# A change to a kernel

A Trainium2 kernel in raw Bass. Each change is traced through the code before it is run; then its result is given, and at the end why.

## The inputs

From the reference program:

~~~python
D_MODEL = 1024
BATCH = 1
SEQ = 512
DEPTH = 1
DEC_BATCH = 8
DEC_SEQ = 4
PAST_LEN = 4096
PAGE_SIZE = 128
MLA_HEADS = 8
QK_NOPE = 64
QK_ROPE = 32
V_HEAD = 64
Q_LORA = 256
KV_LORA = 128
FOX_HEADS = 8
FOX_HEAD_DIM = 64
FOX_W = FOX_HEADS * FOX_HEAD_DIM
MIX_WIDTH = MLA_HEADS * V_HEAD + FOX_W
IN_SIZES = (Q_LORA, KV_LORA, QK_ROPE, FOX_W, FOX_W, FOX_W, FOX_HEADS)
N_IN = sum(IN_SIZES)
IN_SPLITS = tuple(int(v) for v in np.cumsum(IN_SIZES)[:-1])
N_GROUPS = 4
EXPERTS_PER_GROUP = 8
TOP_K = 2
D_EXPERT = 256
Q_BLOCK = 128
ROPE_THETA = 10000.0
EPS = 1e-6
NEG = -1e30
MLA_SCALE = (QK_NOPE + QK_ROPE) ** -0.5
FOX_SCALE = FOX_HEAD_DIM ** -0.5
kernel_name = "hymba_mla_fox_hier_moe_step"
~~~

The reference program's inputs, by name, type and shape:

~~~text
x_prompt: float32 [1, 512, 1024]
x_sample: float32 [8, 4, 1024]
cache_mla_latent: float32 [320, 1, 128, 128]
cache_mla_krope: float32 [320, 1, 128, 32]
cache_fox_k: float32 [320, 1, 128, 8, 64]
cache_fox_v: float32 [320, 1, 128, 8, 64]
cache_fox_logf: float32 [320, 1, 128, 8]
page_table: int32 [8, 32]
c_prompt: float32 [1, 1024]
c_sample: float32 [8, 1024]
w_ada: float32 [1, 1024, 6144]
b_ada: float32 [1, 6144]
g_pre_mix: float32 [1, 1024]
g_post_mix: float32 [1, 1024]
g_pre_ffn: float32 [1, 1024]
g_post_ffn: float32 [1, 1024]
w_in: float32 [1, 1024, 1960]
b_forget: float32 [1, 8]
g_q_lora: float32 [1, 256]
g_kv_lora: float32 [1, 128]
w_uq: float32 [1, 256, 8, 96]
w_uk: float32 [1, 8, 128, 64]
w_uv: float32 [1, 8, 128, 64]
w_o: float32 [1, 1024, 1024]
w_group_router: float32 [1, 1024, 4]
b_group_router: float32 [1, 4]
w_expert_router: float32 [1, 1024, 4, 8]
b_expert_router: float32 [1, 4, 8]
w_gate: float32 [1, 4, 8, 1024, 256]
w_up: float32 [1, 4, 8, 1024, 256]
w_down: float32 [1, 4, 8, 256, 1024]
~~~

## The kernel

This version passes the check below. Parts that the changes do not touch are left out, as marked.

~~~python
from contextlib import ExitStack
import numpy as np
import concourse.bass as bass
from concourse import mybir
F32 = mybir.dt.float32
I32 = mybir.dt.int32
U32 = mybir.dt.uint32
ALU = mybir.AluOpType
ACT = mybir.ActivationFunctionType
AX = mybir.AxisListType
P = 128
D = 1024
KD = D // P
SEQ, NB, NS = 512, 8, 4
RS = NB * NS
PT = SEQ // P
NT = PT + 1
TOK = SEQ + RS
H = 8
QL, KL, R, NOPE, VH, FD = 256, 128, 32, 64, 64, 64
FW = H * FD
PAST, PAGE = 4096, 128
NJ = PAST // P
CJ = 4
NC = NJ // CJ
# ... lines 26 to 35 stand in the diff
FOX_SCALE = FD ** -0.5
HQ = H * NS
CIN = QL + KL + R + H
def side_by_side(tab):
    at, where, parts = 0, {}, []
    for name, a in tab.items():
        where[name] = (at, a.shape[1])
        at += a.shape[1]
        parts.append(a.astype(np.float32))
    return np.concatenate(parts, axis=1), where
def constants():
    p = np.arange(P)
    tab = {}
# ... lines 49 to 59 left out
    half = R // 2
# ... lines 61 to 75 left out
    m[:HQ] = np.tile(np.where(np.arange(NS)[None, :] <= (np.arange(HQ) % NS)[:, None], 0.0, NEG), (1, 2))
    tab["mask_new"] = m
    m = np.zeros((P, P))
    m[0] = 1
    tab["sel_prompt"] = m
    m = np.zeros((P, RS))
    m[1:1 + NB] = np.arange(NB)[:, None] == r[None, :] // NS
    tab["sel_sample"] = m
    tab["quarter"] = (p % QPP)[:, None]
    tab["first8"] = np.tile(8.0 - np.arange(8), (P, 1))
    return side_by_side(tab)
# ... lines 87 to 99 stand in the diff
        self.at = {n: i for i, n in enumerate(names)}
        self.per = [(len(names) + 1) // 2, len(names) // 2]
    def bank(self, name):
        return self.at[name] % 2
    def before(self, name, b):
        i = self.at[name]
        return b * self.per[i % 2] + i // 2
LOOP_UNITS = ([("k", j) for j in range(CJ)] + ["lf"] + [("k", j) for j in range(CJ, NJ)]
              + [("kr", 0)] + [("lat", c) for c in range(3)] + ["qr", ("lat", 3), "fqk", ("kr", 1), ("lat", 4), "cv"]
# ... lines 109 to 115 stand in the diff
        used = [0]
        def region(n):
            used[0] += n
            return ctx.enter_context(nc.sbuf_tensor(f"region{used[0]}", [P, n], F32))
        def sb(n, at=None):
            r, off = at or (region(n), 0)
            return r[:, off:off + n]
        def plus(at, n):
            return at[0], at[1] + n
        def split(v, **k):
            (key, n), = k.items()
            return v.rearrange(f"p (a {key}) -> p a {key}", **k)
        s = {}
        def sem(name):
            if name not in s:
                s[name] = ctx.enter_context(nc.semaphore(name))
            return s[name]
        def bank(i, n=512):
            return ps[:, 512 * i:512 * i + n]
        ctab = sb(cst.shape[1])
        C = {k: ctab[:, at:at + n] for k, (at, n) in where.items()}
# ... lines 137 to 139 left out
        HT0 = (region(KD * TOK), 0)
# ... lines 141 to 143 left out
        ZF0 = (region(NT * 3 * FW), 0)
# ... lines 145 to 149 left out
        krT4 = sb(SEQ)
# ... lines 151 to 167 left out
        SCR = (region(52900 - used[0]), 0)
# ... lines 169 to 226 left out
        wo = split(sb(KD * D, SCR), b=D)
        gb = sb(D, plus(SCR, 8192))
        gbs = sb(D, plus(SCR, 9216))
        yt = [sb(D, plus(SCR, 10240)), sb(D, plus(SCR, 11264))]
        xn2 = [sb(D, plus(SCR, 12288)), sb(D, plus(SCR, 13312))]
        wr = split(sb(KD * 36, plus(SCR, 14336)), b=36)
        rt0 = plus(SCR, 14336 + 288)
        lg = split(sb(NT * 36, rt0), b=36)
        rtmp = [sb(NT * 8, plus(rt0, 340 + 40 * i)) for i in range(8)]
        EW = plus(SCR, 15400)
# ... lines 237 to 267 stand in the diff
        def zdst(i, t):
            r = rows[t]
            return zc[0:r, t, :] if i == 0 else zf[0:r, t, (i - 1) * 512:i * 512]
        @block.sync
        def _(sp):
            sp.dma_start(ctab, cst).then_inc(sem("const_in"), 16)
            sp.dma_start(c9[0:1, :], a["c_prompt"]).then_inc(sem("c_in"), 16)
            sp.dma_start(c9[1:1 + NB, :], a["c_sample"]).then_inc(sem("c_in"), 16)
            w_ada = a["w_ada"][0].rearrange("(k p) n -> p k n", p=P)
            for n in range(12):
# ... lines 278 to 280 left out
                if n == 0:
                    sp.dma_start(b9[0:9, :], a["b_ada"].broadcast_to([9, 6 * D])).then_inc(sem("g_in"), 16)
                    for i, nme in enumerate(names):
                        sp.dma_start(g9[0:9, i, :], a[nme].broadcast_to([9, D])).then_inc(sem("g_in"), 16)
                    for ap, nme in ((gq, "g_q_lora"), (gkv, "g_kv_lora"), (bfg, "b_forget"), (brt[:, 0:NG], "b_group_router")):
                        sp.dma_start(ap, a[nme].broadcast_to([P, ap.shape[1]])).then_inc(sem("vec_in"), 16)
                    sp.dma_start(brt[:, NG:36], a["b_expert_router"].rearrange("l g e -> l (g e)").broadcast_to([P, 32])).then_inc(sem("vec_in"), 16)
# ... lines 288 to 292 left out
            for i in range(4):
                n = 12 + i
                sp.wait_ge(sem("ring_used"), n - 2)
                if i == 0:
                    sp.dma_start(ring[0][:, :, 0:head], w_in[:, :, 0:head]).then_inc(sem("ring0"), 16)
                    sp.dma_start(ring[0][:, :, head:CIN], w_in[:, :, head + 3 * FW:head + 3 * FW + H]).then_inc(sem("ring0"), 16)
# ... lines 299 to 304 stand in the diff
            sp.dma_start(wuv[:, :, :], a["w_uv"][0].rearrange("h c v -> c h v")).then_inc(sem("wu_in"), 16)
            sp.wait_ge(sem("z_d"), 10)
            sp.wait_ge(sem("z_a"), 10)
            for k, (nme, c0) in enumerate((("fk", FW), ("fv", 2 * FW))):
# ... lines 309 to 316 left out
            with sp.Fori(0, NB) as b:
                sp.wait_ge(sem("pv_done0"), b)
                sp.wait_ge(sem("pv_done1"), b)
                sp.dma_start(vnew[0:NS, :], o["s_fv"][bass.ds(b, 1), 0].rearrange("b s h d -> (b s) (h d)")).then_inc(sem("new_in"), 16)
# ... lines 321 to 331 stand in the diff
            sp.dma_start(x[:, 0:PT, :], a["x_prompt"][0].rearrange("(t p) n -> p t n", p=P)).then_inc(sem("rows_in"), 16)
            sp.wait_ge(sem("x_zeroed"), 2)
# ... lines 334 to 339 left out
            def load_expert(e, q, done):
                for src, dst in ((wg, wgu[q][:, :, 0:F]), (wu, wgu[q][:, :, F:2 * F]), (wd, wdn[q][:, :, :])):
# ... lines 342 to 351 stand in the diff
            with sp.Fori(1, EXP // 4) as i:
                for q in range(4):
# ... lines 354 to 372 stand in the diff
            sp.dma_start(o["y_prompt"][0].rearrange("(t p) n -> p t n", p=P), x[:, 0:PT, :]).then_inc(sem("y_out"), 16)
            sp.dma_start(o["y_sample"].rearrange("b s n -> (b s) n"), x[0:RS, PT, :]).then_inc(sem("y_out"), 16)
            sp.wait_ge(sem("y_out"), 32)
# ... lines 376 to 381 stand in the diff
                pool.dma_start(ptab[g:P - QPP + g + 1:QPP, :], a["page_table"].rearrange("b g -> g b"),
                               allow_slow_non_contiguous=True).then_inc(sem("pt_in"), 16)
# ... lines 384 to 387 left out
            pool.tensor_scalar(basef, basef, float(QPP), C["quarter"], ALU.mult, ALU.add).then_inc(sem("idx"), 1)
            pool.wait_ge(sem("idx"), 2)
            q_idx = idx[:, 0:NB].bitcast(U32)
            pool.tensor_copy(q_idx, basef).then_inc(sem("idx"), 1)
            c_idx = idx[:, NB:NB * (NC + 1)].bitcast(U32)
            for c in range(NC):
                pool.tensor_scalar(c_idx[:, c * NB:(c + 1) * NB], basef, float(NC), float(c), ALU.mult, ALU.add).then_inc(sem("idx"), 1)
# ... lines 395 to 404 left out
            def gather(dst, rows_, index, done):
                pool.indirect_dma_start(out=dst, out_offset=None, in_=rows_,
                                        in_offset=bass.IndirectOffsetOnAxis(ap=index, axis=0)).then_inc(done, 16)
# ... lines 408 to 410 left out
            for b in range(NB):
# ... lines 412 to 414 left out
                gather(flat(lfb), lf_rows, q_idx[:, b:b + 1], sem("lf_in"))
                for n in range(2 * NC):
                    if n == 4:
                        if b:
                            pool.wait_ge(sem("pv_done1"), b)
                        gather(flat(lat), lat_rows, q_idx[:, b:b + 1], sem("lat_in"))
                        gather(krb, kr_rows, q_idx[:, b:b + 1], sem("lat_in"))
                    m = 2 * NC * b + n - 4
                    if m >= 0:
                        mb, mn_ = m // (2 * NC), m % (2 * NC)
                        if mn_ < NC:
                            last = ("k", mn_ * CJ + CJ - 1)
                            pool.wait_ge(sem(f"t_ready{U.bank(last)}"), U.before(last, mb) + 1)
# ... lines 428 to 430 left out
                    gather(flat(slot[n % 4]), fk_rows if n < NC else fv_rows,
                           c_idx[:, c * NB + b:c * NB + b + 1], sem(f"slot{n % 4}"))
            pool.wait_ge(sem("mixT_d"), PT)
# ... lines 434 to 480 stand in the diff
            act.activation(cs9[0:9, :], c9[0:9, :], ACT.Silu).then_inc(sem("cs"), 1)
            def norm_stats(v):
                for t in range(NT):
                    if t:
                        act.wait_ge(sem("sq"), NT * v + t)
                    act.activation(ps[:, 0:D], x[:, t, :], ACT.Square, accum_out=st[:, t:t + 1]).then_inc(sem("sq"), 1)
# ... lines 487 to 494 left out
            def hbank(t):
                return ps[:, 2048 + (t % 2) * 1024:2048 + (t % 2) * 1024 + 1024]
# ... lines 497 to 500 left out
            for n in range(0, 20, 2):
# ... lines 502 to 506 left out
                act.activation(d, bank(n % 4)[0:rows[t], 0:d.shape[1]], ACT.Copy).then_inc(sem("z_a"), 1)
# ... lines 508 to 522 left out
            with act.Fori(0, NB) as b:
# ... lines 524 to 564 left out
                for j in range(0, NJ, 2):
# ... lines 566 to 569 left out
                    if j == 12:
                        act.activation(fqk_h[:, :, 0:FD], zf[:, 0:PT, bass.ds(b * FD, FD)], ACT.Copy, scale=FOX_SCALE).then_inc(sem("p_staged"), 1)
                        act.activation(fqk_h[:, :, FD:2 * FD], zf[:, 0:PT, bass.ds(b * FD + FW, FD)], ACT.Copy).then_inc(sem("p_staged"), 1)
                    if j == 16:
                        act.activation(qr_h[:, :, :], qr[:, 0:PT, bass.ds(b * R, R)], ACT.Copy).then_inc(sem("p_staged"), 1)
# ... lines 575 to 577 left out
                act.activation(fqTa[0:FD, :], tb[0:FD, :], ACT.Copy).then_inc(sem("fq"), 1)
                act.activation(fkTa[0:FD, :], tb[FD:2 * FD, :], ACT.Copy).then_inc(*took("fqk"))
                lat_copy(4)
                tb = take("cv")
                act.activation(cv[:, :, :], split(tb[:, 0:PT * VH], b=VH), ACT.Copy).then_inc(*took("cv"))
# ... lines 583 to 602 left out
            for t in range(PT):
                act.wait_ge(sem("mixT_ps"), 2 * t + 1)
                act.activation(hT[:, 0:4, t * P:(t + 1) * P], split(bank(2 * (t % 2)), b=P), ACT.Copy).then_inc(sem("mixT_a"), 1)
            for t in range(NT):
# ... lines 607 to 610 left out
                act.activation(yt[1][0:r, :], ps[0:r, (t % 2) * 1024:(t % 2) * 1024 + 1024], ACT.Square,
# ... lines 612 to 615 left out
            act.wait_ge(sem("mixed"), NT)
            norm_stats(1)
# ... lines 618 to 663 stand in the diff
                act.wait_ge(sem("ysum"), t + 1)
                act.activation(pair[t % 2][0][0:r, :], ysum[t % 2][0:r, :], ACT.Square, accum_out=st[0:r, 30 + t:31 + t]).then_inc(sem("row_sq"), 1)
# ... lines 666 to 668 left out
        def _(pe):
            def mm(out, l, r, start=True, stop=True):
                return pe.matmul(out, l, r, start=start, stop=stop, skip_group_check=True)
            def tr(out, in_):
                return pe.transpose(out, in_, ident[0:in_.shape[0], 0:in_.shape[0]])
# ... lines 674 to 692 left out
            def hbank(t):
                return ps[:, 2048 + (t % 2) * 1024:2048 + (t % 2) * 1024 + 1024]
# ... lines 695 to 1061 left out
            for t in range(NT):
                r = rows[t]
                if t >= 2:
                    pe.wait_ge(sem("h2_a"), t - 1)
                    pe.wait_ge(sem("h2_d"), t - 1)
# ... lines 1067 to 1069 left out
            pe.wait_ge(sem("routing"), 1)
            pe.wait_ge(sem("h2_a"), NT)
            pe.wait_ge(sem("h2_d"), NT)
            cnt_ps = split(bank(3)[:, 0:(NT + 1) * EXP], b=EXP)
            for t in range(NT + 1):
                for u in range(min(t + 1, NT)):
                    w = C["negtri"][:, 0:P] if u == t else C["negtri"][:, P:2 * P]
                    l = mm(cnt_ps[:, t, :], w, both[:, u, :], u == 0, u == min(t, NT - 1))
            l.then_inc(sem("cnt_ps"), 1)
            pe.wait_ge(sem("routing"), 2)
            tr(bank(2)[:, 0:P], over).then_inc(sem("over_ps"), 1)
            pe.wait_ge(sem("routing"), 3)
# ... lines 1082 to 1108 stand in the diff
            def step_down(n, q):
                pe.wait_ge(sem("a_taken"), n + 1)
                if not (isinstance(n, int) and n == 0):
                    pe.wait_ge(sem("y_taken"), n)
                down(q).then_inc(sem("down"), 1)
            def step(i, q, first=False, last=False):
# ... lines 1115 to 1126 stand in the diff
                step(0, q, first=q == 0)
            with pe.Fori(1, EXP // 4 - 1) as i:
                for q in range(4):
                    step(i, q)
            for q in range(4):
# ... lines 1132 to 1151 stand in the diff
            gate_rows(1)
        @block.vector
        def _(dve):
            link = [0]
            def then(ins):
                link[0] += 1
                ins.then_inc(sem("dve_chain"), 1)
                dve.wait_ge(sem("dve_chain"), link[0])
            tt, ts, cp, stt = dve.tensor_tensor, dve.tensor_scalar, dve.tensor_copy, dve.scalar_tensor_tensor
            dve.wait_ge(sem("csT_ps"), 1)
            cp(csT[:, :, :], split(bank(4, KD * 16), b=16)[:, :, 0:9]).then_inc(sem("csT"), 1)
            dve.wait_ge(sem("g_in"), 80)
            for n in range(12):
                dve.wait_ge(sem("ring_used"), n + 1)
                tt(mod[0:9, n * 512:(n + 1) * 512], bank(6 + n % 2)[0:9, :], b9[0:9, n * 512:(n + 1) * 512], ALU.add).then_inc(sem("mod_taken"), 1)
            dve.wait_ge(sem("mod_taken"), 12)
            for v in range(2):
                m = mod[0:9, (3 * v + 1) * D:(3 * v + 2) * D]
                stt(m, m, 1.0, g9[0:9, 2 * v, :], ALU.add, ALU.mult).then_inc(sem("mod_rows"), 1)
                tt(G[0:9, v * D:(v + 1) * D], mod[0:9, (3 * v + 2) * D:(3 * v + 3) * D], g9[0:9, 2 * v + 1, :], ALU.mult).then_inc(sem("G_rows"), 1)
# ... lines 1172 to 1174 left out
            def hbank(t):
                return ps[:, 2048 + (t % 2) * 1024:2048 + (t % 2) * 1024 + 1024]
            def norm_modulate(v, xb):
                dve.wait_ge(sem("sq"), NT * v + NT)
                ts(st[:, 0:NT], st[:, 0:NT], 1.0 / D, EPS, ALU.mult, ALU.add).then_inc(sem("ms"), 1)
# ... lines 1180 to 1183 left out
                for t in range(NT + 1):
                    if t < NT:
                        if t >= 2:
                            dve.wait_ge(sem("xn_used"), NT * v + t - 1)
                        ts(xb[t % 2], x[:, t, :], st[:, 5 + t:6 + t], None, ALU.mult).then_inc(sem("xn"), 1)
                    if t >= 1:
                        m = t - 1
                        dve.wait_ge(sem("xn_used"), NT * v + m + 1)
                        if m < PT:
                            for k in range(KD // 2, KD):
                                ts(hT[:, k, m * P:(m + 1) * P], hbank(m)[:, k * P:(k + 1) * P], modT[:, 16 * v + 8 + k, 0:1],
                                   modT[:, 16 * v + k, 0:1], ALU.mult, ALU.add).then_inc(sem(f"hT_d{v}"), 1)
# ... lines 1196 to 1235 left out
            for t in range(NT):
                then(stt(zc[:, t, 0:QL], zc[:, t, 0:QL], st[:, 10 + t:11 + t], gq, ALU.mult, ALU.mult))
                ins = stt(ckvn[:, t, :], zc[:, t, QL:QL + KL], st[:, 15 + t:16 + t], gkv, ALU.mult, ALU.mult)
# ... lines 1239 to 1306 left out
            with dve.Fori(0, NB) as b:
# ... lines 1308 to 1445 left out
                ts(Osb[:, 0:P], bank(6)[:, 0:P], rin[:, 0:1], None, ALU.mult).then_inc(sem("osb"), 1)
                ts(Osb[:, P:2 * P], bank(6)[:, P:2 * P], rin[:, 1:2], None, ALU.mult).then_inc(sem("osb"), 1)
                p_out(7)
                tb = take("of")
                for p in range(4):
                    for h2 in range(2):
                        at = HQ * p + (2 * p + h2) * NS
                        ins = cp(mixTs[64 * h2:64 * h2 + 64, p, bass.ds(b * NS, NS)], tb[64 * h2:64 * h2 + 64, at:at + NS])
                        if (p, h2) != (3, 1):
                            nxt(ins)
                ins.then_inc(*took("of"))
                tb = take("om")
                cp(olT[:, :, bass.ds(b * NS, NS)], split(tb[:, 0:HQ], b=NS)).then_inc(*took("om"))
# ... lines 1459 to 1463 left out
            cp(hT[:, 0:4, SEQ:TOK], split(bank(7)[:, 0:4 * RS], b=RS)).then_inc(sem("mixTs"), 1)
            cp(hT[:, 4:8, SEQ:TOK], mixTs[:, :, :]).then_inc(sem("mixTs"), 1)
# ... lines 1466 to 1468 left out
            def gates(v):
                dve.wait_ge(sem("gb_ps"), v + 1)
                cp(gb, ps[:, 2048:3072]).then_inc(sem("gb"), 1)
                cp(gbs[0:RS, :], ps[0:RS, 3072:4096]).then_inc(sem("gb"), 1)
# ... lines 1473 to 1475 left out
            for t in range(NT):
                r = rows[t]
                g = gb if t < PT else gbs
                dve.wait_ge(sem("row_sq"), t + 1)
                ts(st[0:r, 20 + t:21 + t], st[0:r, 20 + t:21 + t], 1.0 / D, EPS, ALU.mult, ALU.add).then_inc(sem("row_ms"), 1)
                dve.wait_ge(sem("row_rt"), t + 1)
                then(dve.reciprocal(st[0:r, 25 + t:26 + t], st[0:r, 20 + t:21 + t]))
                then(stt(yt[0][0:r, :], ps[0:r, (t % 2) * 1024:(t % 2) * 1024 + 1024], st[0:r, 25 + t:26 + t], g[0:r, :], ALU.mult, ALU.mult))
                tt(x[0:r, t, :], x[0:r, t, :], yt[0][0:r, :], ALU.add).then_inc(sem("x1_done"), 1)
            dve.wait_ge(sem("x1_done"), NT)
# ... lines 1486 to 1494 stand in the diff
            then(cp(lg[0:RS, PT, :], bank(1)[0:RS, PT * 36:NT * 36]))
            then(tt(lg[:, :, :], lg[:, :, :], brt.unsqueeze(1).broadcast_to([P, NT, 36]), ALU.add))
            v5 = rtmp[0][:, 0:NT]
            ge = split(rtmp[1][:, 0:NT * NG], b=NG)
            then(dve.tensor_reduce(v5, lg[:, :, 0:NG], AX.X, ALU.max))
            tt(ge, lg[:, :, 0:NG], v5.unsqueeze(2).broadcast_to([P, NT, NG]), ALU.subtract).then_inc(sem("router_d"), 1)
            dve.wait_ge(sem("router_a"), 1)
            gw = rtmp[0][:, 5:10]
            then(dve.tensor_reduce(v5, ge, AX.X, ALU.add))
# ... lines 1504 to 1524 left out
            tt(es, es, v5.unsqueeze(2).broadcast_to([P, NT, NE]), ALU.subtract).then_inc(sem("router_d"), 1)
# ... lines 1526 to 1538 left out
            dve.wait_ge(sem("const2_in"), 16)
            for j, hot in enumerate((hot1, hot2)):
                c4 = pick[j].rearrange("p t (g e) -> p t g e", g=NG)
                for g in range(NG):
                    then(tt(c4[:, :, g, :], hot, hotg[:, :, g:g + 1].broadcast_to([P, NT, NE]), ALU.mult))
                then(dve.memset(pick[j][32:64, PT, :], 0.0))
                then(dve.memset(pick[j][64:128, PT, :], 0.0))
            tt(both[:, :, :], pick[0][:, :, :], pick[1][:, :, :], ALU.add).then_inc(sem("routing"), 1)
            dve.wait_ge(sem("cnt_ps"), 1)
# ... lines 1548 to 1618 stand in the diff
            for t in range(NT):
                r = rows[t]
                g = gb if t < PT else gbs
                dve.wait_ge(sem(f"pair_in{t % 2}"), 32 * (t // 2 + 1))
                if t >= 2:
                    dve.wait_ge(sem("y_done"), t - 1)
                then(ts(ysum[t % 2][0:r, :], pair[t % 2][0][0:r, :], wsel[0:r, 0, t:t + 1], None, ALU.mult))
                stt(ysum[t % 2][0:r, :], pair[t % 2][1][0:r, :], wsel[0:r, 1, t:t + 1], ysum[t % 2][0:r, :], ALU.mult, ALU.add).then_inc(sem("ysum"), 1)
                dve.wait_ge(sem("row_sq"), NT + t + 1)
                ts(st[0:r, 30 + t:31 + t], st[0:r, 30 + t:31 + t], 1.0 / D, EPS, ALU.mult, ALU.add).then_inc(sem("row_ms"), 1)
# ... lines 1629 to 1633 left out
                tt(x[0:r, t, :], x[0:r, t, :], yt[0][0:r, :], ALU.add).then_inc(sem("y_done"), 1)
# ... lines 1635 to 1645 left out
def kernel(**inputs):
    import numpy as _np
    import concourse.bacc as _bacc
    from concourse import mybir as _mybir
    from concourse.bass_utils import run_bass_kernel_spmd as _run
    nc = _bacc.Bacc("TRN2", target_bir_lowering=False, num_devices=1)
    arrays, ins, outs = {}, {}, {}
    for name in _INS:
        arr = _np.ascontiguousarray(inputs[name])
        arrays[f"in_{name}_dram"] = arr
        ins[name] = nc.dram_tensor(f"in_{name}_dram", arr.shape, _mybir.dt.from_np(arr.dtype), kind="ExternalInput").ap()
    table, where = constants()
    arrays["constants_dram"] = table
# ... lines 1659 to 1670 stand in the diff
~~~

## The check

Each version is built for the chip and then run in the instruction-level simulator with its race detector on. The run must end, and the outputs must be finite and agree with the reference within bounds. A version can fail by a data race, a semaphore race, a deadlock, NaN or inf, wrong values, a read of memory that it has not written, or a refusal by the build. The simulator fills memory that was never written with NaN and refuses most reads of bytes that still belong to an earlier tile.

## Change 1, to the kernel above

~~~diff
--- before.py
+++ after.py
@@ -26,10 +26,11 @@
 QPP = PAGE // NJ
 NG, NE, F = 4, 8, 256
 EXP = NG * NE
-CAP = P
-KB = -(-TOK // CAP)
-NCOL = EXP * KB
-OVER = 2 * TOK // CAP
+CAP = 64
+OB = 128
+KB = 1 - (CAP - TOK) // OB
+OVER = 2 * TOK // (CAP + 1)
+YROWS = EXP * CAP + OVER * OB
 EPS = 1e-6
 NEG = -1e30
 MLA_SCALE = (NOPE + R) ** -0.5
@@ -87,13 +88,9 @@
 def moe_constants():
     p = np.arange(P)
     tab = {}
-    tab["token"] = np.arange(NT)[None, :] * P + p[:, None]
     tab["first_row"] = np.tile(CAP * np.arange(EXP), (P, 1))
-    tab["first_block"] = np.tile(KB * np.arange(EXP), (P, 1))
-    k, e = 1 + p // EXP, p % EXP
-    tab["over_block"] = (KB * e + k)[:, None]
-    tab["over_expert"] = e[:, None]
-    tab["zeros"] = np.zeros((P, NCOL))
+    tab["over_expert"] = (p % EXP)[:, None]
+    tab["ranks"] = np.tile(OVER - np.arange(OVER), (P, 1))
     return side_by_side(tab)
 class Units:
     def __init__(self, names):
@@ -109,7 +106,7 @@
               + [("lat", c) for c in range(5, 8)] + [("pt", 0), ("pf", 0), ("pf", 1), ("po", 0), ("pt", 1), ("po", 1), ("pt", 2)]
               + [("po", 2), ("pt", 3), ("pm", 0), ("pm", 1), "pn"]
               + [(kind, i + (kind == "pt")) for i in range(3, 7) for kind in ("po", "pt")] + [("po", 7), "of", "om"])
-def layer(nc, a, o, cst, where, h2_rows, block_rows, y_rows, cst2, where2):
+def layer(nc, a, o, cst, where, hs_rows, y_rows, cst2, where2):
     U = Units(LOOP_UNITS)
     with ExitStack() as ctx:
         ps = ctx.enter_context(nc.psum_tensor("ps", [P, 4096], F32))
@@ -237,31 +234,30 @@
         wgu = [split(sb(KD * 2 * F, at), b=2 * F) for at in (ZF0, QA0, SCR, plus(SCR, 6144))]
         wdn = [split(sb(2 * D, at), b=D) for at in (plus(ZF0, 4096), EW, plus(SCR, 4096), plus(SCR, 10240))]
         hg = [sb(D, plus(EW, 2048)), sb(D, plus(EW, 3072))]
-        act_s, act_u = sb(F, plus(EW, 4096)), sb(F, plus(EW, 4352))
-        actT = split(sb(2 * P, plus(EW, 4608)), b=P)
-        hgT = split(sb(KD * P, HT0), b=P)
-        ysb = [sb(D, plus(HT0, D)), sb(D, plus(HT0, 2 * D))]
+        gu_s, act_s = sb(F, plus(EW, 4096)), split(sb(2 * CAP, plus(EW, 4352)), b=CAP)
+        actT = split(sb(2 * CAP, plus(EW, 4480)), b=CAP)
+        hgT = split(sb(KD * CAP, HT0), b=CAP)
+        ysb = [sb(512, plus(HT0, D)), sb(512, plus(HT0, D + 512))]
+        h2r = [sb(D, plus(ZF0, 6144)), hg[0], hg[1], xn2[0], xn2[1]]
+        zero = sb(512, plus(SCR, 20480))
         pair = [[sb(D, plus(ZF0, D * (2 * q + j))) for j in range(2)] for q in range(2)]
         ysum = [sb(D, plus(ZF0, 4 * D)), sb(D, plus(ZF0, 5 * D))]
         qflat = qr.rearrange("p t n -> p (t n)")
         pick = [split(qflat[:, 160 * j:160 * j + 160], b=EXP) for j in range(2)]
         both, place, yplace, scr32 = [split(qflat[:, 160 * j:160 * j + 160], b=EXP) for j in range(2, 6)]
-        tabf = qflat[:, 960:960 + NCOL]
-        tabi = qflat[:, 960 + NCOL:960 + 2 * NCOL].bitcast(U32)
         moe_tab = ncumT[:, 0:cst2.shape[1]]
         C2 = {k: moe_tab[:, at:at + n] for k, (at, n) in where2.items()}
-        placef = split(krT4[:, 0:4 * NT], b=NT)
-        placei = split(krT4[:, 20:20 + 4 * NT], b=NT).bitcast(U32)
+        placef = split(krT4[:, 0:2 * NT], b=NT)
+        placei = split(krT4[:, 20:20 + 2 * NT], b=NT).bitcast(U32)
         wsel = split(krT4[:, 40:40 + 2 * NT], b=NT)
         over = krT4[:, 64:64 + P]
-        overT, rank, osel = krT4[:, 304:304 + P], krT4[:, 193:194], krT4[:, 280:280 + 2 * OVER]
+        overT, rank, osel = krT4[:, 304:304 + P], krT4[:, 193:194], krT4[:, 280:280 + OVER]
         ybase = [krT4[:, 432 + EXP * q:432 + EXP * (q + 1)] for q in range(2)]
-        olistf = krT4[:, 204:204 + 2 * OVER + 1]
-        olisti = krT4[:, 224:224 + 2 * OVER + 1].bitcast(I32)
-        ocolf = krT4[:, 250:251]
-        ocoli = krT4[:, 251:252].bitcast(U32)
+        olistf = krT4[:, 204:204 + OVER + 1]
+        olisti = krT4[:, 224:224 + OVER + 1].bitcast(I32)
         KIND_F, KIND_M = 0, 1
-        y_blocks = y_rows.rearrange("(c p) n -> c p n", p=CAP)
+        h_blocks = hs_rows.rearrange("(c p) (h n) -> c h p n", p=CAP, h=2)
+        y_blocks = y_rows.rearrange("(c p) (h n) -> c h p n", p=CAP, h=2)
         block = ctx.enter_context(nc.Block())
         rows = [P] * PT + [RS]
         names = ["g_pre_mix", "g_post_mix", "g_pre_ffn", "g_post_ffn"]
@@ -299,6 +295,10 @@
                 else:
                     at = head + (i - 1) * FW
                     sp.dma_start(ring[n % 3][:, :, :], w_in[:, :, at:at + FW]).then_inc(sem(f"ring{n % 3}"), 16)
+            sp.wait_ge(sem("zeroed"), 1)
+            for q in range(8):
+                sp.dma_start(hs_rows.rearrange("(p c) (h n) -> p (c h) n", p=P, h=2)[:, 8 * q:8 * q + 8, :],
+                             zero.unsqueeze(1).broadcast_to([P, 8, 512])).then_inc(sem("hs_zero"), 16)
             sp.wait_ge(sem("modT"), 1)
             sp.dma_start(wuq[:, :, :], a["w_uq"][0].rearrange("(k p) h n -> p k (h n)", p=P)).then_inc(sem("wu_in"), 16)
             sp.dma_start(wuk[:, :, :], a["w_uk"][0].rearrange("h c n -> c h n")).then_inc(sem("wu_in"), 16)
@@ -321,11 +321,6 @@
                 sp.dma_start(cnew[0:NS, :], o["s_ckv"][bass.ds(b, 1), 0].rearrange("b s n -> (b s) n")).then_inc(sem("new_in"), 16)
             sp.wait_ge(sem("loop_done"), 3)
             sp.dma_start(moe_tab, cst2).then_inc(sem("const2_in"), 16)
-            for m in range(OVER):
-                sp.dma_start(y_blocks[EXP + m], ctab[:, 0:D]).then_inc(sem("c_in"), 16)
-            sp.wait_ge(sem("c_in"), 32 + 16 * OVER)
-            sp.wait_ge(sem("const2_in"), 16)
-            sp.dma_start(block_rows, C2["zeros"]).then_inc(sem("table_zero"), 16)
             sp.dma_start(wo[:, :, :], a["w_o"][0].rearrange("(k p) n -> p k n", p=P)).then_inc(sem("wo_in"), 16)
             sp.wait_ge(sem("mixT_a"), PT)
             sp.wait_ge(sem("mixT_d"), PT)
@@ -342,10 +337,6 @@
                     sp.dma_start(dst, src[bass.ds(e, 1)].rearrange("e p k f -> (e p) k f")).then_inc(done, 16)
             for q in range(2):
                 load_expert(q, q, sem(f"ew_in{q}"))
-            for t in range(NT):
-                sp.wait_ge(sem("h2_a"), t + 1)
-                sp.wait_ge(sem("h2_d"), t + 1)
-                sp.dma_start(h2_rows[t * P:t * P + rows[t], :], xn2[t % 2][0:rows[t], :]).then_inc(sem(f"h2_out{t % 2}"), 16)
             sp.wait_ge(sem("x1_done"), NT)
             for q in range(2, 4):
                 load_expert(q, q, sem(f"ew_in{q}"))
@@ -354,19 +345,20 @@
                     sp.wait_ge(sem("down"), 4 * i + q - 3)
                     load_expert(4 * i + q, q, sem(f"ew_in{q}"))
             sp.wait_ge(sem("olist"), 1)
-            flag = sp.value_load(olisti[0:1, 2 * OVER:2 * OVER + 1], min_val=0, max_val=OVER)
+            flag = sp.value_load(olisti[0:1, OVER:OVER + 1], min_val=0, max_val=OVER)
             with sp.If(flag > 0):
                 sp.wait_ge(sem("down"), EXP)
                 for m in range(OVER):
                     if m:
-                        sp.wait_ge(sem("down"), EXP + m)
-                    c = sp.value_load(olisti[0:1, m:m + 1], min_val=0, max_val=NCOL - 1)
-                    e = sp.value_load(olisti[0:1, OVER + m:OVER + m + 1], min_val=0, max_val=EXP - 1)
+                        sp.wait_ge(sem("down"), EXP + 2 * m)
+                    e = sp.value_load(olisti[0:1, m:m + 1], min_val=0, max_val=EXP - 1)
                     load_expert(e, 0, sem("ew_in0"))
-                    sp.dma_start(ocolf, block_rows[:, bass.ds(c, 1)], allow_slow_non_contiguous=True).then_inc(sem("ocol_in"), 16)
-                    sp.wait_ge(sem("y_taken"), EXP + 2 * m + 2)
-                    sp.dma_start(y_blocks[EXP + m], ysb[0]).then_inc(sem("y_out0"), 16)
-                    sp.wait_ge(sem("y_out0"), 8 * EXP + 16 * (m + 1))
+                    for half in range(2):
+                        n = 2 * m + half
+                        sp.wait_ge(sem("y_taken"), EXP + n + 1)
+                        for h in range(2):
+                            sp.dma_start(y_blocks[EXP + n, h], ysb[0][64 * h:64 * h + 64, :]).then_inc(sem("y_out0"), 16)
+                        sp.wait_ge(sem("y_out0"), 16 * EXP + 32 * (n + 1))
                 sp.drain()
             sp.nop().then_inc(sem("over_done"), 1)
             sp.wait_ge(sem("y_done"), NT)
@@ -376,6 +368,7 @@
         @block.gpsimd
         def _(pool):
             pool.memset(x[:, PT, :], 0.0).then_inc(sem("x_zeroed"), 1)
+            pool.memset(zero, 0.0).then_inc(sem("zeroed"), 1)
             ptab = idx[:, NB * (NC + 1):NB * (NC + 1) + NB].bitcast(I32)
             pool.wait_ge(sem("const_in"), 16)
             for g in range(QPP):
@@ -434,47 +427,42 @@
             pool.wait_ge(sem("mixT_a"), PT)
             pool.memset(x[:, PT, :], 0.0).then_inc(sem("x_zeroed"), 1)
             pool.wait_ge(sem("placed"), 1)
-            pool.wait_ge(sem("const2_in"), 16)
             pool.tensor_copy(placei[:, :, :], placef[:, :, :]).then_inc(sem("placei"), 1)
             pool.tensor_copy(olisti, olistf).then_inc(sem("olist"), 1)
             pool.wait_ge(sem("placei"), 1)
-            pool.wait_ge(sem("table_zero"), 16)
-            flat_table = block_rows.rearrange("p (n o) -> (p n) o", o=1)
+            pool.wait_ge(sem("hs_zero"), 128)
+            pool.wait_ge(sem("h2_a"), NT)
+            pool.wait_ge(sem("h2_d"), NT)
             for t in range(NT):
                 for j in range(2):
-                    pool.indirect_dma_start(out=flat_table, in_=C2["token"][0:rows[t], t:t + 1], in_offset=None,
+                    pool.indirect_dma_start(out=hs_rows, in_=h2r[t][0:rows[t], :], in_offset=None,
                                             out_offset=bass.IndirectOffsetOnAxis(ap=placei[0:rows[t], j, t:t + 1], axis=0)
                                             ).then_inc(sem("scattered"), 16)
             pool.wait_ge(sem("scattered"), 32 * NT)
-            pool.dma_start(tabf, block_rows).then_inc(sem("table_in"), 16)
-            pool.wait_ge(sem("table_in"), 16)
-            pool.tensor_copy(tabi, tabf).then_inc(sem("placei"), 1)
-            pool.wait_ge(sem("placei"), 2)
-            pool.wait_ge(sem("h2_out0"), 48)
-            pool.wait_ge(sem("h2_out1"), 32)
             for n in range(EXP):
                 if n >= 2:
                     pool.wait_ge(sem("h_ps"), n - 1)
-                gather(hg[n % 2], h2_rows, tabi[:, KB * n:KB * n + 1], sem(f"hg_in{n % 2}"))
+                for h in range(2):
+                    pool.dma_start(hg[n % 2][CAP * h:CAP * h + CAP, 0:512], h_blocks[n, h]).then_inc(sem(f"hg_in{n % 2}"), 16)
             pool.wait_ge(sem("olist"), 1)
-            flag = pool.value_load(olisti[0:1, 2 * OVER:2 * OVER + 1], min_val=0, max_val=OVER)
+            flag = pool.value_load(olisti[0:1, OVER:OVER + 1], min_val=0, max_val=OVER)
             with pool.If(flag > 0):
                 pool.wait_ge(sem("h_ps"), EXP)
-                for m in range(OVER):
-                    pool.wait_ge(sem("ocol_in"), 16 * (m + 1))
-                    pool.tensor_copy(ocoli, ocolf).then_inc(sem("ocoli"), 1)
-                    pool.wait_ge(sem("ocoli"), m + 1)
-                    gather(hg[0], h2_rows, ocoli, sem("hg_in0"))
-                    pool.wait_ge(sem("hg_in0"), 8 * EXP + 16 * (m + 1))
+                for n in range(2 * OVER):
+                    if n:
+                        pool.wait_ge(sem("h_ps"), EXP + n)
+                    for h in range(2):
+                        pool.dma_start(hg[0][CAP * h:CAP * h + CAP, 0:512], h_blocks[EXP + n, h]).then_inc(sem("hg_in0"), 16)
+                    pool.wait_ge(sem("hg_in0"), 16 * EXP + 32 * (n + 1))
                 pool.drain()
             pool.wait_ge(sem("over_done"), 1)
-            pool.wait_ge(sem("y_out0"), 16 * (EXP // 2))
-            pool.wait_ge(sem("y_out1"), 16 * (EXP // 2))
+            pool.wait_ge(sem("y_out0"), 32 * (EXP // 2))
+            pool.wait_ge(sem("y_out1"), 32 * (EXP // 2))
             for t in range(NT):
                 if t >= 2:
                     pool.wait_ge(sem("paired"), t - 1)
                 for j in range(2):
-                    gather(pair[t % 2][j][0:rows[t], :], y_rows, placei[0:rows[t], 2 + j, t:t + 1], sem(f"pair_in{t % 2}"))
+                    gather(pair[t % 2][j][0:rows[t], :], y_rows, placei[0:rows[t], j, t:t + 1], sem(f"pair_in{t % 2}"))
         @block.scalar
         def _(act):
             act.wait_ge(sem("c_in"), 32)
@@ -618,46 +606,54 @@
             modulate(1)
             for t in range(NT):
                 act.wait_ge(sem("h2_ps"), t + 1)
-                if t >= 2:
-                    act.wait_ge(sem(f"h2_out{t % 2}"), 16 * (t // 2))
-                act.activation(xn2[t % 2][0:rows[t], 0:512], hbank(t)[0:rows[t], 0:512], ACT.Copy).then_inc(sem("h2_a"), 1)
+                act.activation(h2r[t][0:rows[t], 0:512], hbank(t)[0:rows[t], 0:512], ACT.Copy).then_inc(sem("h2_a"), 1)
             act.wait_ge(sem("router_d"), 1)
             act.activation(rtmp[1][:, 0:NT * NG], rtmp[1][:, 0:NT * NG], ACT.Exp).then_inc(sem("router_a"), 1)
             act.wait_ge(sem("router_d"), 2)
             act.activation(rtmp[3], rtmp[3], ACT.Exp).then_inc(sem("router_a"), 1)
-            def act_step(n, q):
+            def act_step(n):
                 act.wait_ge(sem("gu"), n + 1)
                 if not (isinstance(n, int) and n == 0):
-                    act.wait_ge(sem("act_u"), n)
-                act.activation(act_s, bank(2, F), ACT.Silu).then_inc(sem("silu"), 1)
+                    act.wait_ge(sem("a_ps"), n)
+                act.activation(gu_s, bank(2, F), ACT.Copy).then_inc(sem("gu_taken"), 1)
+            def act_gate(n):
+                act.wait_ge(sem("a_ps"), n + 1)
                 if not (isinstance(n, int) and n == 0):
-                    act_out(n - 1, (q - 1) % 4)
+                    act.wait_ge(sem("a_taken"), n)
+                act.activation(act_s[:, :, :], split(bank(3, 2 * P), b=P)[:, :, 0:CAP], ACT.Silu).then_inc(sem("silu"), 1)
             def act_out(n, q):
                 act.wait_ge(sem("down"), n + 1)
                 if not (isinstance(n, int) and n < 2):
-                    act.wait_ge(sem(f"y_out{q % 2}"), (n - q % 2) * 8)
-                act.activation(ysb[q % 2], ps[:, 2048:3072], ACT.Copy).then_inc(sem("y_taken"), 1)
+                    act.wait_ge(sem(f"y_out{q % 2}"), (n - q % 2) * 16)
+                act.activation(ysb[q % 2], bank(4), ACT.Copy).then_inc(sem("y_taken"), 1)
                 act.wait_ge(sem("y_taken"), n + 1)
-                act.dma_start(y_blocks[bass.ds(n, 1)].rearrange("c p n -> (c p) n"), ysb[q % 2]).then_inc(sem(f"y_out{q % 2}"), 16)
+                for h in range(2):
+                    act.dma_start(y_blocks[bass.ds(n, 1), h].rearrange("c p n -> (c p) n"), ysb[q % 2][64 * h:64 * h + 64, :]).then_inc(sem(f"y_out{q % 2}"), 16)
             for q in range(4):
-                act_step(q, q)
+                act_step(q)
+                if q:
+                    act_out(q - 1, q - 1)
+                act_gate(q)
             with act.Fori(1, EXP // 4) as i:
                 for q in range(4):
-                    act_step(4 * i + q, q)
+                    act_step(4 * i + q)
+                    act_out(4 * i + q - 1, (q - 1) % 4)
+                    act_gate(4 * i + q)
             act_out(EXP - 1, 3)
             act.wait_ge(sem("olist"), 1)
-            flag = act.value_load(olisti[0:1, 2 * OVER:2 * OVER + 1], min_val=0, max_val=OVER)
+            flag = act.value_load(olisti[0:1, OVER:OVER + 1], min_val=0, max_val=OVER)
             with act.If(flag > 0):
-                act.wait_ge(sem("y_out1"), 16 * (EXP // 2))
-                act.wait_ge(sem("y_out0"), 16 * (EXP // 2))
-                for m in range(OVER):
-                    act.wait_ge(sem("gu"), EXP + m + 1)
-                    act.activation(act_s, bank(2, F), ACT.Silu).then_inc(sem("silu"), 1)
-                    act.wait_ge(sem("down"), EXP + m + 1)
-                    if m:
-                        act.wait_ge(sem("y_out0"), 8 * EXP + 16 * m)
-                    for half in range(2):
-                        act.activation(ysb[0][:, half * 512:half * 512 + 512], bank(4 + half), ACT.Copy).then_inc(sem("y_taken"), 1)
+                act.wait_ge(sem("y_out1"), 32 * (EXP // 2))
+                act.wait_ge(sem("y_out0"), 32 * (EXP // 2))
+                for n in range(2 * OVER):
+                    act.wait_ge(sem("gu"), EXP + n + 1)
+                    act.activation(gu_s, bank(2, F), ACT.Copy).then_inc(sem("gu_taken"), 1)
+                    act.wait_ge(sem("a_ps"), EXP + n + 1)
+                    act.activation(act_s[:, :, :], split(bank(3, 2 * P), b=P)[:, :, 0:CAP], ACT.Silu).then_inc(sem("silu"), 1)
+                    act.wait_ge(sem("down"), EXP + n + 1)
+                    if n:
+                        act.wait_ge(sem("y_out0"), 16 * EXP + 32 * n)
+                    act.activation(ysb[0], bank(4), ACT.Copy).then_inc(sem("y_taken"), 1)
                 act.drain()
             for t in range(NT):
                 r = rows[t]
@@ -1082,27 +1078,28 @@
             mm(bank(2)[:, P:P + 1], C["negtri"][:, 0:P], overT[:, 0:1])
             mm(bank(2)[:, 2 * P:3 * P], overT, C["negtri"][:, 0:P]).then_inc(sem("over_ps"), 1)
             pe.wait_ge(sem("routing"), 4)
-            mm(bank(2)[:, 0:2 * OVER], C["negtri"][:, P:2 * P], osel).then_inc(sem("over_ps"), 1)
+            mm(bank(2)[:, 0:OVER], C["negtri"][:, P:2 * P], osel).then_inc(sem("over_ps"), 1)
             pe.wait_ge(sem("placed"), 1)
             def rows_T(q2):
-                for k in range(KD):
-                    l = tr(ps[:, k * P:(k + 1) * P], hg[q2][:, k * P:(k + 1) * P])
+                for j in range(4):
+                    l = tr(ps[:, j * P:(j + 1) * P], hg[q2][:, j * P:(j + 1) * P])
                 return l
             def gate_up(q):
                 for k in range(KD):
-                    l = mm(bank(2), hgT[:, k, :], wgu[q][:, k, :], k == 0, k == KD - 1)
+                    mm(bank(2)[0:CAP, 0:F], hgT[:, k, :], wgu[q][:, k, 0:F], k == 0, k == KD - 1)
+                    l = mm(bank(2)[CAP:2 * CAP, 0:F], hgT[:, k, :], wgu[q][:, k, F:2 * F], k == 0, k == KD - 1)
                 return l
             def act_T():
                 for k in range(2):
-                    l = tr(bank(3)[:, k * P:(k + 1) * P], act_u[:, k * P:(k + 1) * P])
+                    l = tr(bank(3)[:, k * P:(k + 1) * P], gu_s[:, k * P:(k + 1) * P])
                 return l
             def down(q):
-                for half in range(2):
-                    for k in range(2):
-                        l = mm(bank(4 + half), actT[:, k, :], wdn[q][:, k, half * 512:half * 512 + 512], k == 0, k == 1)
+                for k in range(2):
+                    for half in range(2):
+                        l = mm(bank(4)[CAP * half:CAP * half + CAP, :], actT[:, k, :], wdn[q][:, k, half * 512:half * 512 + 512], k == 0, k == 1)
                 return l
             def step_rows(n, q):
-                pe.wait_ge(sem(f"hg_in{q % 2}"), (n - q % 2) * 8 + 16)
+                pe.wait_ge(sem(f"hg_in{q % 2}"), (n - q % 2) * 16 + 32)
                 if not (isinstance(n, int) and n == 0):
                     pe.wait_ge(sem("h_taken"), n)
                 rows_T(q % 2).then_inc(sem("h_ps"), 1)
@@ -1115,12 +1112,16 @@
                 n = 4 * i + q
                 pe.wait_ge(sem(f"ew_in{q}"), 48 * i + 48)
                 pe.wait_ge(sem("h_taken"), n + 1)
+                if not first:
+                    pe.wait_ge(sem("gu_taken"), n)
                 gate_up(q).then_inc(sem("gu"), 1)
                 if not last:
                     step_rows(n + 1, (q + 1) % 4)
                 if not first:
                     step_down(n - 1, (q - 1) % 4)
-                pe.wait_ge(sem("act_u"), n + 1)
+                pe.wait_ge(sem("gu_taken"), n + 1)
+                if not first:
+                    pe.wait_ge(sem("a_taken"), n)
                 act_T().then_inc(sem("a_ps"), 1)
             step_rows(0, 0)
             for q in range(4):
@@ -1132,20 +1133,20 @@
                 step(EXP // 4 - 1, q, last=q == 3)
             step_down(EXP - 1, 3)
             pe.wait_ge(sem("olist"), 1)
-            flag = pe.value_load(olisti[0:1, 2 * OVER:2 * OVER + 1], min_val=0, max_val=OVER)
+            flag = pe.value_load(olisti[0:1, OVER:OVER + 1], min_val=0, max_val=OVER)
             with pe.If(flag > 0):
                 pe.wait_ge(sem("y_taken"), EXP)
-                for m in range(OVER):
-                    pe.wait_ge(sem("hg_in0"), 8 * EXP + 16 * (m + 1))
+                for n in range(2 * OVER):
+                    pe.wait_ge(sem("hg_in0"), 16 * EXP + 32 * (n + 1))
                     rows_T(0).then_inc(sem("h_ps"), 1)
-                    pe.wait_ge(sem("h_taken"), EXP + m + 1)
-                    pe.wait_ge(sem("ew_in0"), 12 * EXP + 48 * (m + 1))
+                    pe.wait_ge(sem("h_taken"), EXP + n + 1)
+                    pe.wait_ge(sem("ew_in0"), 12 * EXP + 48 * (n // 2 + 1))
                     gate_up(0).then_inc(sem("gu"), 1)
-                    pe.wait_ge(sem("act_u"), EXP + m + 1)
+                    pe.wait_ge(sem("gu_taken"), EXP + n + 1)
                     act_T().then_inc(sem("a_ps"), 1)
-                    pe.wait_ge(sem("a_taken"), EXP + m + 1)
+                    pe.wait_ge(sem("a_taken"), EXP + n + 1)
                     down(0).then_inc(sem("down"), 1)
-                    pe.wait_ge(sem("y_taken"), EXP + 2 * m + 2)
+                    pe.wait_ge(sem("y_taken"), EXP + n + 1)
                 pe.drain()
             pe.wait_ge(sem("y_taken"), EXP)
             pe.wait_ge(sem("over_done"), 1)
@@ -1486,9 +1487,7 @@
             norm_modulate(1, xn2)
             for t in range(NT):
                 dve.wait_ge(sem("h2_ps"), t + 1)
-                if t >= 2:
-                    dve.wait_ge(sem(f"h2_out{t % 2}"), 16 * (t // 2))
-                cp(xn2[t % 2][0:rows[t], 512:D], hbank(t)[0:rows[t], 512:D]).then_inc(sem("h2_d"), 1)
+                cp(h2r[t][0:rows[t], 512:D], hbank(t)[0:rows[t], 512:D]).then_inc(sem("h2_d"), 1)
             dve.wait_ge(sem("lg_ps"), 1)
             then(dve.memset(lg[:, PT, :], 0.0))
             then(cp(lg[:, 0:PT, :], split(bank(1)[:, 0:PT * 36], b=36)))
@@ -1548,71 +1547,61 @@
             cnt_ps = split(bank(3)[:, 0:(NT + 1) * EXP], b=EXP)
             then(ts(place[:, :, :], cnt_ps[:, 0:NT, :], -1.0, -1.0, ALU.mult, ALU.add))
             for k in range(1, KB):
-                then(ts(over[:, (k - 1) * EXP:k * EXP], cnt_ps[:, NT, :], -1.0 - CAP * k, None, ALU.is_le))
+                then(ts(over[:, (k - 1) * EXP:k * EXP], cnt_ps[:, NT, :], -1.0 - CAP - OB * (k - 1), None, ALU.is_le))
             dve.sem_inc(sem("routing"), 1)
             dve.wait_ge(sem("over_ps"), 1)
             cp(overT, bank(2)[:, 0:P]).then_inc(sem("routing"), 1)
             dve.wait_ge(sem("over_ps"), 2)
             then(ts(rank, bank(2)[:, P:P + 1], -1.0, None, ALU.mult))
             dve.wait_ge(sem("routing"), 3)
-            then(ts(osel[:, 0:OVER], C["first8"][:, 0:OVER], rank, overT[:, 0:1], ALU.is_equal, ALU.mult))
-            then(ts(osel[:, OVER:2 * OVER], osel[:, 0:OVER], C2["over_expert"], None, ALU.mult))
-            eb = C2["first_block"].unsqueeze(1).broadcast_to([P, NT, EXP])
+            then(ts(osel, C2["ranks"], rank, overT[:, 0:1], ALU.is_equal, ALU.mult))
+            ts(osel, osel, C2["over_expert"], None, ALU.mult).then_inc(sem("routing"), 1)
             rb = C2["first_row"].unsqueeze(1).broadcast_to([P, NT, EXP])
             then(tt(yplace[:, :, :], rb, place[:, :, :], ALU.add))
-            then(dve.memset(both[:, :, :], 0.0))
             then(cp(ybase[0], C2["first_row"]))
             for k in range(1, KB):
-                then(ts(ybase[1], bank(2)[:, 2 * P + (k - 1) * EXP:2 * P + k * EXP], float(CAP), float(CAP * (EXP + OVER - k)), ALU.mult, ALU.add))
+                first = CAP + OB * (k - 1)
+                then(ts(ybase[1], bank(2)[:, 2 * P + (k - 1) * EXP:2 * P + k * EXP], float(OB), float(EXP * CAP + OVER * OB - first), ALU.mult, ALU.add))
                 then(tt(ybase[0], ybase[1], ybase[0], ALU.subtract))
-                then(ts(scr32[:, :, :], place[:, :, :], float(CAP * k), None, ALU.is_ge))
-                then(tt(both[:, :, :], both[:, :, :], scr32[:, :, :], ALU.add))
+                then(ts(scr32[:, :, :], place[:, :, :], float(first), None, ALU.is_ge))
                 then(tt(scr32[:, :, :], scr32[:, :, :], ybase[0].unsqueeze(1).broadcast_to([P, NT, EXP]), ALU.mult))
                 then(tt(yplace[:, :, :], yplace[:, :, :], scr32[:, :, :], ALU.add))
                 then(cp(ybase[0], ybase[1]))
-            ts(osel[:, 0:OVER], osel[:, 0:OVER], C2["over_block"], None, ALU.mult).then_inc(sem("routing"), 1)
-            then(ts(place[:, :, :], place[:, :, :], float(NCOL), None, ALU.mult))
-            then(stt(place[:, :, :], both[:, :, :], 1.0 - CAP * NCOL, place[:, :, :], ALU.mult, ALU.add))
-            then(tt(place[:, :, :], place[:, :, :], eb, ALU.add))
             for j in range(2):
-                for kind, v in enumerate((place, yplace)):
-                    then(tt(scr32[:, :, :], pick[j][:, :, :], v[:, :, :], ALU.mult))
-                    then(dve.tensor_reduce(placef[:, 2 * kind + j, :], scr32[:, :, :], AX.X, ALU.add))
+                then(tt(scr32[:, :, :], pick[j][:, :, :], yplace[:, :, :], ALU.mult))
+                then(dve.tensor_reduce(placef[:, j, :], scr32[:, :, :], AX.X, ALU.add))
             dve.wait_ge(sem("over_ps"), 3)
-            then(ts(olistf[:, 0:2 * OVER], bank(2)[:, 0:2 * OVER], -1.0, None, ALU.mult))
-            dve.tensor_reduce(olistf[:, 2 * OVER:2 * OVER + 1], over, AX.X, ALU.add).then_inc(sem("placed"), 1)
+            then(ts(olistf[:, 0:OVER], bank(2)[:, 0:OVER], -1.0, None, ALU.mult))
+            dve.tensor_reduce(olistf[:, OVER:OVER + 1], over, AX.X, ALU.add).then_inc(sem("placed"), 1)
             def rows_in():
-                return cp(hgT.rearrange("p k n -> p (k n)"), ps[:, 0:D])
+                return cp(hgT.rearrange("p (h j) n -> p j h n", h=2), ps[:, 0:512].rearrange("p (j h n) -> p j h n", j=4, h=2))
             def act_in():
-                return cp(actT.rearrange("p k n -> p (k n)"), bank(3)[:, 0:2 * P])
-            def dve_step(n, first=False, last=False):
-                dve.wait_ge(sem("silu"), n + 1)
-                if not first:
-                    dve.wait_ge(sem("a_ps"), n)
-                tt(act_u, act_s, bank(2)[:, F:2 * F], ALU.mult).then_inc(sem("act_u"), 1)
+                return tt(actT[:, :, :], act_s[:, :, :], split(bank(3, 2 * P), b=P)[:, :, CAP:2 * CAP], ALU.mult)
+            def dve_step(n, last=False):
                 if not last:
+                    dve.wait_ge(sem("gu"), n + 1)
                     dve.wait_ge(sem("h_ps"), n + 2)
                     rows_in().then_inc(sem("h_taken"), 1)
-                dve.wait_ge(sem("a_ps"), n + 1)
+                dve.wait_ge(sem("silu"), n + 1)
+                if not (isinstance(n, int) and n == 0):
+                    dve.wait_ge(sem("down"), n)
                 act_in().then_inc(sem("a_taken"), 1)
             dve.wait_ge(sem("h_ps"), 1)
             rows_in().then_inc(sem("h_taken"), 1)
             for q in range(4):
-                dve_step(q, first=q == 0)
+                dve_step(q)
             with dve.Fori(1, EXP // 4 - 1) as i:
                 for q in range(4):
                     dve_step(4 * i + q)
             for q in range(4):
                 dve_step(EXP - 4 + q, last=q == 3)
             dve.wait_ge(sem("olist"), 1)
-            flag = dve.value_load(olisti[0:1, 2 * OVER:2 * OVER + 1], min_val=0, max_val=OVER)
+            flag = dve.value_load(olisti[0:1, OVER:OVER + 1], min_val=0, max_val=OVER)
             with dve.If(flag > 0):
-                for m in range(OVER):
-                    dve.wait_ge(sem("h_ps"), EXP + m + 1)
+                for n in range(2 * OVER):
+                    dve.wait_ge(sem("h_ps"), EXP + n + 1)
                     rows_in().then_inc(sem("h_taken"), 1)
-                    dve.wait_ge(sem("silu"), EXP + m + 1)
-                    tt(act_u, act_s, bank(2)[:, F:2 * F], ALU.mult).then_inc(sem("act_u"), 1)
-                    dve.wait_ge(sem("a_ps"), EXP + m + 1)
+                    dve.wait_ge(sem("silu"), EXP + n + 1)
                     act_in().then_inc(sem("a_taken"), 1)
                 dve.drain()
             gates(1)
@@ -1659,12 +1648,11 @@
     cst = nc.dram_tensor("constants_dram", table.shape, _mybir.dt.float32, kind="ExternalInput").ap()
     for i, (name, shape) in enumerate(_OUTS):
         outs[name] = nc.dram_tensor(f"out_{i}_dram", shape, _mybir.dt.float32, kind="ExternalOutput").ap()
-    h2_rows = nc.dram_tensor("h2_rows", (TOK, D), _mybir.dt.float32, kind="Internal").ap()
-    block_rows = nc.dram_tensor("block_rows", (CAP, NCOL), _mybir.dt.float32, kind="Internal").ap()
-    y_rows = nc.dram_tensor("y_rows", ((EXP + OVER) * CAP, D), _mybir.dt.float32, kind="Internal").ap()
+    hs_rows = nc.dram_tensor("hs_rows", (YROWS, D), _mybir.dt.float32, kind="Internal").ap()
+    y_rows = nc.dram_tensor("y_rows", (YROWS, D), _mybir.dt.float32, kind="Internal").ap()
     table2, where2 = moe_constants()
     arrays["moe_constants_dram"] = table2
     cst2 = nc.dram_tensor("moe_constants_dram", table2.shape, _mybir.dt.float32, kind="ExternalInput").ap()
-    layer(nc, ins, outs, cst, where, h2_rows, block_rows, y_rows, cst2, where2)
+    layer(nc, ins, outs, cst, where, hs_rows, y_rows, cst2, where2)
     r = _run(nc, [arrays], core_ids=[0])
     return tuple(r.results[0][f"out_{i}_dram"] for i in range(len(_OUTS)))
~~~

### Trace

1. The diff in order.
 - Constants: `CAP` 64, `OB` 128, `KB`, `OVER`, `YROWS`; moe table gains `ranks`, loses token and block columns.
 - `layer` arguments: `hs_rows` replaces `h2_rows` and `block_rows`.
 - Buffers: `gu_s`, `act_s`, `actT`, `hgT`, `ysb`, `h2r`, `zero`, smaller `placef`; `osel`, `olistf` in terms of the new `OVER`; `h_blocks`, `y_blocks`.
 - sync: zeroing of `hs_rows` (`zeroed`, `hs_zero`); h2 stores and table zeroing removed; overflow stores in halves.
 - gpsimd: memset of `zero`, scatter of h2 rows to `hs_rows`, plain loads into `hg`.
 - scalar: copy of bank 2, Silu from bank 3, output from bank 4.
 - tensor: 64-row gate/up and down in partition halves; over-list matmul in bank 2; `gu_taken` waits.
 - vector: `h2r` copies, placement arithmetic, the position of `routing` 4, the step loop.
 - kernel(): DRAM tensors.

2. Constants. (64-544)//128 = -480//128 = -4, so `KB` = 5, and (KB-1)*EXP = 128 fills `over`. `OVER` = 1088//65 = 16; every overflow block needs at least 65 assigned rows, so 16 is enough. `YROWS` = 2048+2048 = 4096. In krT4, `olistf` is 204:221, `olisti` 224:241, `osel` 280:296 and `overT` 304:432: no overlap.

3. Row numbers. For k=1, `first` = 64 and `ybase[1]` = -128*rank + 4096 - 64. A place of 64 with rank 16 gives row 2048; rank 1 gives 3968. `ranks` = 16-m selects the same m, and block EXP+2m+half starts at 64*(32+2m+half) = 2048+128m+64*half. The two agree. For k=2, `first` = 192 and the subtraction of the previous base replaces it. Indices stay below 4096.

4. `hs_rows` zeroing. Pool writes `zero` and increments `zeroed`; sync waits 1. The view is [128, 64, 512], eight slices of 8, so `hs_zero` reaches 128, which pool awaits before the scatter. Could another user of SCR+20480 overwrite `zero` meanwhile? The early users of SCR are left out; on the printed lines `EW` plus 4608 ends at 20008, below 20480.

5. `h2r`. ZF0+6144..7168 lies inside 7680 and past `wdn[0]`, which ends at 6144. `hg` and `xn2` serve as the other four. Does pool overwrite `hg` before the scatter has read it? `pool.wait_ge(sem("scattered"), 32 * NT)` = 160 precedes the loads. The scatter waits `h2_a` 5 and `h2_d` 5, so both column halves are written. The last tile uses `rows[t]` = 32 partitions.

6. Expert data path. `hg` rows 0-63 hold columns 0:512 and rows 64-127 columns 512:1024. Four transposes give (j,h,n) in bank 0; `rows_in` puts them at k = 4h+j, which is feature h*512+j*128+p. Gate goes to bank 2 partitions 0:64, up to 64:128: both groups are open in one bank. The Trainium skill's PSUM page makes groups in different quadrants of a bank independent, so the interleaved starts do not clear each other. After `act_T`, columns 0:64 are gate and 64:128 up. `down` likewise uses two partition halves of bank 4, and `ysb` halves go to column halves of `y_rows`.

7. Step semaphores.
 - n=0: gate_up, gu=1; ACT copies, `gu_taken`=1; rows 1 are transposed; act_T, a_ps=1; Silu, silu=1; DVE act_in, a_taken=1.
 - n=1: PE waits `h_taken` 2 and `gu_taken` 1, runs gate_up, then down(0) on a_taken 1; ACT takes bank 4, y_taken=1; act_T waits gu_taken 2, a_taken 1.
 - Middle n=5: gate_up waits gu_taken 5; down(4) waits a_taken 5, y_taken 4; DVE waits gu 6 before replacing hgT and down 5 before replacing actT.
 - n=31: `last` skips the next rows; final down waits a_taken 32.
 No cycle: down(n-1) precedes act_T(n) on PE, and ACT's act_out(n-1) precedes act_gate(n) likewise.

8. DMA counts. `hg_in0` needs 32 at n=0 and 64 at n=2; two loads of 16 each, gated by h_ps. `y_out0` needs 32 at n=2; after 16 experts it is 512 = 32*16 = 16*EXP. Overflow waits continue from 512 by 32, with `ew_in0` from 384 = 12*EXP by 48 per pair. These agree.

9. Over-list in bank 2. `routing` goes 1 with `both`, 2 by `sem_inc`, 3 with `overT`, and now 4 on `ts(osel, osel, C2["over_expert"], ...)`. PE then runs `pe.wait_ge(sem("routing"), 4)` and `mm(bank(2)[:, 0:OVER], ...)`, a write to bank 2 on all 128 partitions. Is DVE finished with bank 2 by then? After the increment come `yplace`, the `ybase[0]` copy, then for k=1..4 `ts(ybase[1], bank(2)[:, 2 * P + (k - 1) * EXP:...], ...)`: columns 256:288 up to 352:384 of that same bank.

10. Test for an order. PE's next semaphore from DVE is `placed`, after that matmul. DVE's only wait on it is `dve.wait_ge(sem("over_ps"), 3)`, after the whole loop. `dve_chain` is waited on by DVE alone. So the four reads and the PE write have no order. The deleted lines show the difference: `ts(osel..., C2["over_block"], ...).then_inc(sem("routing"), 1)` stood after the loop, so the fourth increment followed the last bank 2 read.

11. Do disjoint columns save it? The Trainium skill's PSUM page says TensorE writing and VectorE reading one bank and quadrant together collide even at disjoint columns, returning an error and wrong read data. Both accesses cover every quadrant. The unordered pair exists in straight-line code, whether or not an expert overflows.

12. Other banks. ACT's Silu and DVE's act_in both read bank 3, but `silu` orders them and a_taken orders the next act_T. Bank 0 is ordered by h_taken, bank 4 by y_taken.

13. Weighing. Arithmetic, layout and step counters close. The remaining fault is bank 2: a matmul released by `routing` 4 against the `ybase[1]` reads, met before the expert loop. The forecast is a data race in the form of a PSUM bank conflict; the residual chance of a pass is that disjoint columns go unreported.

Verdict before the run: it fails with a data race (chance of passing: 17 in 100).

### Result

The version failed with a data race.

~~~text
PsumBankConflict: PSUM bank conflict (core 0): DVE READ(ps) and the earlier PE WRITE(ps) both use PSUM bank 2, partitions 0-31, and nothing orders them: the earlier instruction is PE instruction #5815 and engine DVE is only synchronized with PE instructions through #5814.
Prior Instruction I-4319 :  PE Matmult wait:S[routing]>=4 out=[dt.float32@ps_set+1024:[[4096, 128], [1, 16]]] in=[dt.float32@region27729_set+280:[[512, 128], [1, 16]], dt.float32@region2193_set+512:[[2193, 128], [1, 128]]] start_tensor_calc=True stop_tensor_calc=True tile_size=(128, 128) tile_position=(0, 0)  update:S[over_ps]++1
Current Instruction I-6961 : DVE TensorScalarPtr wait:S[dve_chain]>=141 out=[dt.float32@region27729_set+464:[[512, 128], [1, 32]]] in=[dt.float32@ps_set+1280:[[4096, 128], [1, 32]], 128, 4032] op0=AluOpType.mult reverse0=False op1=AluOpType.add reverse1=False apply_transpose=False is_tensor_scalar_addr=False is_scalar_tensor_tensor=False is_tensor_tensor_scan=False negate_second_output=False  update:S[dve_chain]++1
~~~

## Trying a fix

Steps 9 to 11 found it: PE #5815, the `osel` matmul released by `routing` 4, against I-6961, the first `ybase[1]` read (`ps+1280`, addend 4032, `dve_chain` 141). The fourth `routing` increment has to follow the last of the four bank 2 reads.

~~~diff
--- before.py
+++ after.py
@@ -1556,5 +1556,4 @@
             dve.wait_ge(sem("routing"), 3)
             then(ts(osel, C2["ranks"], rank, overT[:, 0:1], ALU.is_equal, ALU.mult))
-            ts(osel, osel, C2["over_expert"], None, ALU.mult).then_inc(sem("routing"), 1)
             rb = C2["first_row"].unsqueeze(1).broadcast_to([P, NT, EXP])
             then(tt(yplace[:, :, :], rb, place[:, :, :], ALU.add))
@@ -1568,4 +1567,5 @@
                 then(tt(yplace[:, :, :], yplace[:, :, :], scr32[:, :, :], ALU.add))
                 then(cp(ybase[0], ybase[1]))
+            ts(osel, osel, C2["over_expert"], None, ALU.mult).then_inc(sem("routing"), 1)
             for j in range(2):
                 then(tt(scr32[:, :, :], pick[j][:, :, :], yplace[:, :, :], ALU.mult))
~~~

Each `ybase[1]` read is now awaited through `dve_chain` before the `osel` multiply can raise `routing` to 4, so the matmul follows all four. No count changes, and DVE needs nothing from PE in between, so no deadlock arises. The loop does not touch `osel`. The remaining risk is a second fault in the reworked expert pipeline or its scratch reuse, which the first run stopped too early to exercise. Chance of passing: 83 in 100.

The patched version passed the check.

The run confirms the order of the `osel` matmul after the four `ybase[1]` reads, and the expert pipeline ended with outputs within bounds in the simulator; the patched version was not run on a chip. The patch cures the fault. It gives up the overlap of that matmul with the placement loop, as before the change. Both hunks are one move, and no other printed place needs mending.

## Why change 1 failed

The rule that decides the case is in the message (one bank, nothing orders the two accesses) and in the Trainium skill's PSUM page: TensorE writing against VectorE reading one bank and quadrant collides even at disjoint columns, with an error and wrong data. Before the change the fourth increment stood after reads that `then` had awaited. A chip would be harmed where the two overlap in time (not run).

The trace in hindsight. The forecast was right. Steps 9 to 11 decided it, and they hold. Step 4 partly rested on left-out lines ("The early users of SCR are left out"). The result settles the doubt left in step 13, that "disjoint columns go unreported": columns 0:16 against 256:288 were reported. The pass of the patched version, which keeps the halved layout, the step counters and the `hs_rows` zeroing, agrees with steps 2 to 8 in the simulator only.

To carry over. When a semaphore increment moves earlier among one engine's instructions, list what the waiting engine then accesses in PSUM. Check by bank and quadrant, not by column, whether the first engine still reads or writes there afterwards with nothing to order the two.
